# A change to a kernel

A Trainium2 kernel in Tile. Each change is traced through the code before it is run; then its result is given, and at the end why.

## The inputs

From the reference program:

~~~python
D_MODEL = 2048
BATCH = 1
SEQ = 256
DEPTH = 2
GRID_W = 64
HEAD_DIM = 128
NA_HEADS = D_MODEL // HEAD_DIM
NA_WIN_ROWS = 8
NA_WIN_COLS = 16
DIL_GROUPS = ((128, 1), (512, 4), (2048, 16))
DIL_HEADS = 8
ROPE_THETA = 500000.0
ROPE_DIM = HEAD_DIM // 4
D_FF = 4 * D_MODEL
N_MIXERS = 2
BLOCK_Q = 128
EPS = 1e-6
NEG = -1e30
kernel_name = "hybrid_natten_dilated_encoder"
_drawn_inputs = setup_inputs
def setup_inputs(seed: int = 0) -> dict:
    key = jax.random.key(seed)
    ks = jax.random.split(key, 16)
    f32 = jnp.float32
    G = len(DIL_GROUPS)
    def w(k, shape, fan_in):
        return jax.random.normal(k, shape, f32) * (fan_in ** -0.5)
    def gain(k):
        return 1.0 + 0.02 * jax.random.normal(k, (D_MODEL,), f32)
    return {
        "x": jax.random.normal(ks[0], (BATCH, SEQ, D_MODEL), f32),
        "na_norm": gain(ks[1]),
        "na_wqkv": w(ks[2], (D_MODEL, 3 * NA_HEADS * HEAD_DIM), D_MODEL),
        "na_rpb": 0.1 * jax.random.normal(ks[3], (NA_HEADS, 2 * NA_WIN_ROWS - 1, 2 * NA_WIN_COLS - 1), f32),
        "na_wo": w(ks[4], (NA_HEADS * HEAD_DIM, D_MODEL), NA_HEADS * HEAD_DIM),
        "ffn0_norm": gain(ks[5]),
        "ffn0_w1": w(ks[6], (D_MODEL, D_FF), D_MODEL),
        "ffn0_w2": w(ks[7], (D_FF, D_MODEL), D_FF),
        "dil_norm": gain(ks[8]),
        "dil_wqkv": w(ks[9], (D_MODEL, G * 3 * DIL_HEADS * HEAD_DIM), D_MODEL),
        "dil_wo": w(ks[10], (DIL_HEADS * HEAD_DIM, D_MODEL), DIL_HEADS * HEAD_DIM),
        "ffn1_norm": gain(ks[11]),
        "ffn1_w1": w(ks[12], (D_MODEL, D_FF), D_MODEL),
        "ffn1_w2": w(ks[13], (D_FF, D_MODEL), D_FF),
        "final_norm": gain(ks[14]),
    }
def setup_inputs(seed=0):
    import zlib
    import numpy as np
    out = dict(_drawn_inputs(seed))
    spreads = {}
    factors = {'na_norm': 7.214,
     'na_rpb': 2.717,
     'ffn0_norm': 2.935,
     'dil_norm': 8.0,
     'ffn1_norm': 12.824,
     'final_norm': 7.816}
    for name, (base, spread) in spreads.items():
        noise = np.random.default_rng([zlib.crc32(name.encode()), seed]).standard_normal(out[name].shape)
        drawn = base * np.exp(spread * noise) if base else spread * noise
        out[name] = __import__('jax').numpy.asarray(drawn.astype(out[name].dtype))
    for name, factor in factors.items():
        out[name] = (out[name] * factor).astype(out[name].dtype)
    return out
~~~

## The kernel

This version passes the check below.

~~~python
from contextlib import ExitStack
import concourse.bass as bass
import concourse.tile as tile
from concourse import mybir
from concourse.masks import make_identity
from concourse._compat import with_exitstack
F32 = mybir.dt.float32
F32R = mybir.dt.float32r
AF = mybir.ActivationFunctionType
ALU = mybir.AluOpType
AX = mybir.AxisListType
P = 128
T = 256
D = 2048
KT = D // P
NB = D // 512
HD = 128
DFF = 8192
EPS = 1e-6
SCALE = HD ** -0.5
GRID_W = 64
ROWS = T // GRID_W
RPB = 15 * 31
class Step:
    def __init__(self, src, quarters):
        self.src = src
        self.quarters = quarters
        self.evac = []
        self.tasks = [[] for _ in range(4)]
        self.post = []
@with_exitstack
def tile_encoder(ctx: ExitStack, tc: tile.TileContext, ins, out):
    nc = tc.nc
    const = ctx.enter_context(tc.tile_pool(name="const", bufs=1))
    wpool = ctx.enter_context(tc.tile_pool(name="wpool", bufs=3))
    hlpool = ctx.enter_context(tc.tile_pool(name="hlpool", bufs=4))
    big = ctx.enter_context(tc.tile_pool(name="big", bufs=9))
    mid = ctx.enter_context(tc.tile_pool(name="mid", bufs=9))
    tmp = ctx.enter_context(tc.tile_pool(name="tmp", bufs=2))
    small = ctx.enter_context(tc.tile_pool(name="small", bufs=4))
    ps_acc = ctx.enter_context(tc.tile_pool(name="ps_acc", bufs=3, space=bass.MemoryType.PSUM))
    ps_misc = ctx.enter_context(tc.tile_pool(name="ps_misc", bufs=2, space=bass.MemoryType.PSUM))
    ctx.enter_context(tc.manual_schedule())
    x = const.tile([P, 2, D], F32, name="x")
    ident = const.tile([P, P], F32, name="ident")
    make_identity(nc, ident)
    gT = const.tile([P, 4, KT], F32, name="gT")
    namask = const.tile([P, GRID_W], F32, name="namask")
    rope_c = const.tile([32, T], F32, name="rope_c")
    rope_s = const.tile([32, T], F32, name="rope_s")
    x_in = ins["x"].rearrange("(t p) d -> p t d", p=P)
    steps = []
    def load(i):
        if i >= len(steps):
            return
        s = steps[i]
        s.w = wpool.tile([P, 4, 512], F32, name="w", tag="w")
        s.hi, s.lo = [None] * 2, [None] * 2
        if i == 0:
            for u in range(2):
                nc.sync.dma_start(s.w[:, 2 * u:2 * u + 2, :], s.src[:, 2 * u:2 * u + 2, :])
        else:
            nc.sync.dma_start(s.w, s.src)
    def prep(i, u):
        if i >= len(steps):
            return
        s = steps[i]
        hi = hlpool.tile([P, 2, 512], F32R, name="wh", tag="wh")
        lo = hlpool.tile([P, 2, 512], F32R, name="wl", tag="wl")
        part = s.w[:, 2 * u:2 * u + 2, :]
        nc.scalar.copy(hi, part)
        nc.vector.tensor_tensor(out=lo, in0=part, in1=hi.bitcast(F32), op=ALU.subtract)
        s.hi[u], s.lo[u] = hi, lo
    def block(w, k, c):
        return w[4 * k * P:4 * (k + 1) * P, c:c + 512].rearrange("(a p) n -> p a n", p=P)
    def split(dst_hi, dst_lo, src):
        nc.scalar.copy(dst_hi, src)
        nc.vector.tensor_tensor(out=dst_lo, in0=src, in1=dst_hi.bitcast(F32), op=ALU.subtract)
    def gemm_cols(w, col, xT, nk, done):
        acc = {}
        made = []
        for k in range(nk):
            def quarter(s, n, k=k):
                if k == 0:
                    if n % 2 == 0:
                        acc[n // 2] = ps_acc.tile([P, 2, 512], F32, name="acc", tag="acc")
                    js, parts = range(n // 2 * 2, n // 2 * 2 + 2), range(n % 2 * 2, n % 2 * 2 + 2)
                else:
                    js, parts = range(4), (n,)
                for j in js:
                    o = acc[j // 2][:, j % 2, :]
                    cs = slice(j * P, (j + 1) * P)
                    for a in parts:
                        xt = xT[k][:, a]
                        first = k == 0 and a == 0
                        last = k == nk - 1 and a == 3
                        nc.tensor.matmul(o, s.hi[a // 2][:, a % 2, cs], xt.rearrange("p h t -> p (h t)"),
                                         start=first, stop=False)
                        nc.tensor.matmul(o[:, :T], s.lo[a // 2][:, a % 2, cs], xt[:, 0, :],
                                         start=False, stop=last)
            s = Step(block(w, k, col), quarter)
            steps.append(s)
            made.append(s)
        for j in range(2):
            def ev(j=j):
                b = tmp.tile([P, 2, T], F32, name="b", tag="b", bufs=2)
                nc.scalar.copy(b, acc[j][:, :, T:])
                z = tmp.tile([P, 2, T], F32, name="z", tag="z", bufs=2)
                nc.vector.tensor_tensor(out=z, in0=acc[j][:, :, :T], in1=b, op=ALU.add)
                acc[("z", j)] = z
            made[-1].evac.append(ev)
        made[-1].post.append(lambda: done([acc[("z", j)] for j in range(2)]))
        return made
    def gemm_rows(w, col, xT, ks, acc, first_k, last_k):
        made = []
        for k in ks:
            def quarter(s, a, k=k):
                if k == first_k and a == 0:
                    acc[0] = ps_acc.tile([P, 2, 512], F32, name="acc", tag="acc")
                for tb in range(2):
                    o = acc[0][:, tb, :]
                    ts_ = slice(tb * P, (tb + 1) * P)
                    xh, xl = xT[k][:, a, 0, ts_], xT[k][:, a, 1, ts_]
                    wh, wl = s.hi[a // 2][:, a % 2, :], s.lo[a // 2][:, a % 2, :]
                    nc.tensor.matmul(o, xh, wh, start=(k == first_k and a == 0), stop=False)
                    nc.tensor.matmul(o, xh, wl, start=False, stop=False)
                    nc.tensor.matmul(o, xl, wh, start=False, stop=(k == last_k and a == 3))
            s = Step(block(w, k, col), quarter)
            steps.append(s)
            made.append(s)
        return made
    class Norm:
        def __init__(self, n, perm):
            self.n, self.perm = n, perm
            self.xT = [None] * NB
            self.ss = small.tile([P, 2, NB], F32, name="ss", tag="ss", bufs=2)
        def squares(self, c):
            for tb in range(2):
                junk = tmp.tile([P, 512], F32, name="junk", tag="p", bufs=5)
                nc.scalar.activation(junk, x[:, tb, c * 512:(c + 1) * 512], AF.Square,
                                     accum_out=self.ss[:, tb, c:c + 1])
        def transposes(self, c, half):
            self.tp = ps_misc.tile([P, 2, T], F32, name="misc", tag="misc")
            for a in range(2):
                kt = 4 * c + 2 * half + a
                for tb in range(2):
                    nc.tensor.transpose(self.tp[:, a, tb * P:(tb + 1) * P], x[:, tb, kt * P:(kt + 1) * P], ident)
        def parts(self, c, half):
            if half == 0:
                self.xT[c] = big.tile([P, 4, 2, T], F32R, name="xT", tag="big")
            xT = self.xT[c]
            for a in range(2 * half, 2 * half + 2):
                src = self.tp[:, a % 2, :]
                hi, lo = xT[:, a, 0, :], xT[:, a, 1, :]
                if self.perm:
                    src = src.rearrange("p (j s r) -> p r s j", s=4, r=4)
                    hi = hi.rearrange("p (r s j) -> p r s j", s=4, r=4)
                    lo = lo.rearrange("p (r s j) -> p r s j", s=4, r=4)
                g = gT[:, self.n, 4 * c + a:4 * c + a + 1]
                nc.scalar.activation(hi, src, AF.Copy, scale=g)
                if self.perm:
                    gx = tmp.tile([P, T], F32, name="gx", tag="p", bufs=5)
                    nc.vector.tensor_scalar(out=gx.rearrange("p (r s j) -> p r s j", s=4, r=4), in0=src,
                                            scalar1=g, scalar2=None, op0=ALU.mult)
                    nc.vector.tensor_tensor(out=xT[:, a, 1, :], in0=gx, in1=xT[:, a, 0, :].bitcast(F32),
                                            op=ALU.subtract)
                else:
                    nc.vector.scalar_tensor_tensor(out=lo, in0=src, scalar=g, in1=hi.bitcast(F32),
                                                   op0=ALU.mult, op1=ALU.subtract)
        def rstd(self):
            r = rsqrt_mean(self.ss)
            self.r = r
            self.rw = tmp.tile([P, 2, P], F32, name="rw", tag="p", bufs=5)
            nc.vector.tensor_copy(self.rw, r.unsqueeze(2).to_broadcast([P, 2, P]))
        def rows(self):
            self.bc_ps = ps_misc.tile([P, 2, T], F32, name="misc", tag="misc")
            for tb in range(2):
                nc.tensor.matmul(self.bc_ps[:, 0, tb * P:(tb + 1) * P], self.rw[:, tb, :], ident,
                                 start=True, stop=True)
        def rows_out(self):
            self.bc = small.tile([P, T], F32, name="rbc", tag="rbc", bufs=2)
            src, dst = self.bc_ps[:, 0, :], self.bc
            if self.perm:
                src = src.rearrange("p (j s r) -> p r s j", s=4, r=4)
                dst = dst.rearrange("p (r s j) -> p r s j", s=4, r=4)
            nc.vector.tensor_copy(dst, src)
        def cols(self):
            self.r_ps = ps_misc.tile([P, 2, T], F32, name="misc", tag="misc")
            for tb in range(2):
                nc.tensor.matmul(self.r_ps[:, 0, 2 * tb:2 * tb + 2], self.bc[:, tb * P:(tb + 1) * P],
                                 ident[:, 0:2], start=True, stop=True)
        def cols_out(self):
            self.r = small.tile([P, 2], F32, name="rstd", tag="rstd", bufs=2)
            nc.vector.tensor_copy(self.r, self.r_ps[:, 0, 0:4].rearrange("p (t u) -> p t u", u=2)[:, :, 0])
    def rsqrt_mean(ss):
        a = small.tile([P, 2], F32, name="ms", tag="ms", bufs=2)
        nc.vector.tensor_reduce(out=a, in_=ss, op=ALU.add, axis=AX.X)
        nc.vector.tensor_scalar(out=a, in0=a, scalar1=1.0 / D, scalar2=EPS, op0=ALU.mult, op1=ALU.add)
        r = small.tile([P, 2], F32, name="rstd", tag="rstd", bufs=2)
        nc.scalar.sqrt(r, a)
        nc.vector.reciprocal(r, r)
        u = small.tile([P, 2], F32, name="ru", tag="ru", bufs=2)
        nc.vector.tensor_tensor(out=u, in0=r, in1=r, op=ALU.mult)
        nc.vector.tensor_tensor(out=u, in0=u, in1=a, op=ALU.mult)
        nc.vector.tensor_scalar(out=u, in0=u, scalar1=-0.5, scalar2=1.5, op0=ALU.mult, op1=ALU.add)
        nc.vector.tensor_tensor(out=r, in0=r, in1=u, op=ALU.mult)
        return r
    def add_rows(made, col_block, acc, norm, chunk_done):
        cs = slice(col_block * 512, (col_block + 1) * 512)
        for tb in range(2):
            made[-1].evac.append(lambda tb=tb: nc.vector.tensor_tensor(
                out=x[:, tb, cs], in0=x[:, tb, cs], in1=acc[0][:, tb, :], op=ALU.add))
        if norm is not None:
            made[-1].post.append(lambda: norm().squares(col_block))
        if chunk_done is not None:
            chunk_done(made[-1], col_block)
    later = []
    def at(i, pe=None, post=None, quarter=1):
        later.append((i, pe, post, quarter))
    def pending_norm(get):
        def chunk_done(step, c):
            i = steps.index(step)
            for half in range(2):
                at(i + 1, lambda half=half: get().transposes(c, half), lambda half=half: get().parts(c, half),
                   quarter=1 + half)
            if c == NB - 1:
                at(i, None, lambda: get().rstd())
                at(i + 2, lambda: get().rows(), lambda: get().rows_out())
                if get().perm:
                    at(i + 3, lambda: get().cols(), lambda: get().cols_out())
        return chunk_done
    norms = [Norm(0, False), None, None, None]
    n0 = norms[0]
    na_oT = [None] * 4
    rpb = ins["rpb"]
    class NaHeads:
        def __init__(self, c):
            self.c = c
        def load_bias(self, h):
            if h == 0:
                self.bias = big.tile([P, 4, 6, GRID_W], F32, name="bias", tag="big")
            for e in range(2):
                nc.sync.dma_start(self.bias[e * GRID_W:(e + 1) * GRID_W, h],
                                  bass.AP(rpb.tensor, (self.c * 4 + h) * RPB + (5 - e) * 31 - 48,
                                          [[1, GRID_W], [31, 6], [1, GRID_W]]))
        def mask_bias(self):
            v = self.bias.rearrange("p h o c -> p (h o) c")
            nc.vector.tensor_tensor(out=v, in0=v, in1=namask.unsqueeze(1).to_broadcast([P, 24, GRID_W]),
                                    op=ALU.add)
        def qk(self, which):
            t = mid.tile([P, 4, T], F32, name="qk", tag="mid")
            setattr(self, which, t)
            scale = SCALE if which == "q" else 1.0
            def done(zs):
                for j, z in enumerate(zs):
                    nc.vector.scalar_tensor_tensor(
                        out=t[:, 2 * j:2 * j + 2, :], in0=z, scalar=scale,
                        in1=n0.bc.unsqueeze(1).to_broadcast([P, 2, T]), op0=ALU.mult, op1=ALU.mult)
            return done
        def v_out(self, acc):
            self.v = mid.tile([P, 2, 512], F32, name="v", tag="mid")
            for tb in range(2):
                nc.scalar.activation(self.v[:, tb, :], acc[0][:, tb, :], AF.Copy, scale=n0.r[:, tb:tb + 1])
        def s1_pe(self, h):
            s = ps_misc.tile([P, 2, T], F32, name="misc", tag="misc")
            self.s = s
            for tb in range(2):
                nc.tensor.matmul(s[:, tb, :], self.q[:, h, tb * P:(tb + 1) * P], self.k[:, h, :],
                                 start=True, stop=True)
        def s1_post(self, h):
            p = tmp.tile([P, 2, T], F32, name="p", tag="p", bufs=5)
            for tb in range(2):
                nc.vector.tensor_tensor(out=p[:, tb, :].rearrange("p (r c) -> p r c", c=GRID_W),
                                        in0=self.s[:, tb, :].rearrange("p (r c) -> p r c", c=GRID_W),
                                        in1=self.bias[:, h, 2 - 2 * tb:6 - 2 * tb, ::-1], op=ALU.add)
            softmax(p)
            setattr(self, f"p{h}", p)
        def s2_pe(self, h):
            pt = ps_misc.tile([P, 2, T], F32, name="misc", tag="misc")
            self.pt = pt
            p = getattr(self, f"p{h}")
            for kt in range(2):
                for tb in range(2):
                    nc.tensor.transpose(pt[:, kt, tb * P:(tb + 1) * P], p[:, tb, kt * P:(kt + 1) * P], ident)
        def s2_post(self, h):
            t = tmp.tile([P, 2, T], F32, name="pT", tag="p", bufs=5)
            nc.scalar.copy(t, self.pt)
            setattr(self, f"pT{h}", t)
        def s3_pe(self, h):
            o = ps_misc.tile([P, 2, T], F32, name="misc", tag="misc")
            self.o = o
            pT = getattr(self, f"pT{h}")
            for kt in range(2):
                nc.tensor.matmul(o[:, 0, :], self.v[:, kt, h * P:(h + 1) * P], pT[:, kt, :],
                                 start=(kt == 0), stop=(kt == 1))
        def s3_post(self, h):
            if na_oT[self.c] is None:
                na_oT[self.c] = big.tile([P, 4, 2, T], F32R, name="oT", tag="big")
            t = na_oT[self.c]
            split(t[:, h, 0, :], t[:, h, 1, :], self.o[:, 0, :])
    def softmax(p):
        m = small.tile([P, 2], F32, name="m", tag="m")
        nc.vector.tensor_reduce(out=m, in_=p, op=ALU.max, axis=AX.X, negate=True)
        z = small.tile([P, 2], F32, name="sum", tag="sum")
        for tb in range(2):
            nc.scalar.activation(p[:, tb, :], p[:, tb, :], AF.Exp, bias=m[:, tb:tb + 1],
                                 accum_out=z[:, tb:tb + 1])
        nc.vector.reciprocal(z, z)
        for tb in range(2):
            nc.vector.tensor_scalar(out=p[:, tb, :], in0=p[:, tb, :], scalar1=z[:, tb:tb + 1], scalar2=None,
                                    op0=ALU.mult)
    wqkv = ins["na_wqkv"]
    NA_TASKS = ("s1", 0), ("s1", 1), ("s2", 0), ("s1", 2), ("s3", 0), ("s2", 1), ("s1", 3), ("s3", 1), \
        ("s2", 2), ("s3", 2), ("s2", 3), ("s3", 3)
    for c in range(4):
        H = NaHeads(c)
        H.done = {}
        for n, which in enumerate("qk"):
            made = gemm_cols(wqkv, n * D + c * 512, n0.xT, 4, lambda zs, H=H, which=which: H.done[which](zs))
            made[-1].evac.insert(0, lambda H=H, which=which: H.done.__setitem__(which, H.qk(which)))
        i = steps.index(made[0])
        for h in range(4):
            at(i + h, None, lambda H=H, h=h: H.load_bias(h))
        acc = {}
        made = gemm_rows(wqkv, 2 * D + c * 512, n0.xT, range(4), acc, 0, 3)
        made[-1].evac.append(lambda H=H, acc=acc: H.v_out(acc))
        i = steps.index(made[0])
        at(i, None, H.mask_bias)
        for n, (task, h) in enumerate(NA_TASKS):
            at(i + 1 + n, lambda H=H, h=h, task=task: getattr(H, task + "_pe")(h),
               lambda H=H, h=h, task=task: getattr(H, task + "_post")(h))
    def out_rows(w, xT, nk, norm, chunk_done, order=None):
        accs = [{} for _ in range(NB)]
        order = order or [(c, k) for c in range(NB) for k in range(nk)]
        for c, k in order:
            made = gemm_rows(w, c * 512, xT, [k], accs[c], 0, nk - 1)
            if k == nk - 1:
                add_rows(made, c, accs[c], norm, chunk_done)
        return made
    def begin_norm(n, perm):
        norms[n] = Norm(n, perm)
        return pending_norm(lambda: norms[n])
    out_rows(ins["na_wo"], na_oT, 4, lambda: norms[1], begin_norm(1, False),
             [(c, k) for c in range(3) for k in range(3)] + [(c, 3) for c in range(3)] + [(3, k) for k in range(4)])
    def ffn(norm, w1, w2, next_norm, next_done):
        for g in range(4):
            hT = [None] * 4
            for c in range(4):
                def done(zs, c=c, hT=hT):
                    t = hT[c] = big.tile([P, 4, 2, T], F32R, name="hT", tag="big")
                    for z in zs:
                        nc.vector.scalar_tensor_tensor(
                            out=z, in0=z, scalar=0.0, in1=norm.bc.unsqueeze(1).to_broadcast([P, 2, T]),
                            op0=ALU.max, op1=ALU.mult)
                        nc.scalar.activation(z, z, AF.Square)
                    for j, z in enumerate(zs):
                        split(t[:, 2 * j:2 * j + 2, 0, :], t[:, 2 * j:2 * j + 2, 1, :], z)
                gemm_cols(w1, (4 * g + c) * 512, norm.xT, 4, done)
            w2g = w2[g * D:(g + 1) * D, :]
            last = g == 3
            out_rows(w2g, hT, 4, next_norm if last else None, next_done if last else None)
    ffn(norms[1], ins["ffn0_w1"], ins["ffn0_w2"], lambda: norms[2], begin_norm(2, True))
    n2 = norms[2]
    dil_oT = [None] * 2
    rope = {}
    def make_rope():
        dm = mid.tile([P, 2, 512], F32, name="dmask", tag="mid")
        nc.scalar.dma_start(dm, ins["dmask"].rearrange("p (t k) -> p t k", t=2))
        rope["mask"] = dm
        for which, scale in (("q", SCALE), ("k", 1.0)):
            a = tmp.tile([P, T], F32, name="ra", tag="ra" + which, bufs=1)
            b = tmp.tile([32, T], F32, name="rb", tag="rb" + which, bufs=1)
            nc.vector.tensor_scalar(out=a, in0=n2.bc, scalar1=scale, scalar2=None, op0=ALU.mult)
            nc.vector.tensor_tensor(out=b, in0=a[:32], in1=rope_s, op=ALU.mult)
            nc.vector.tensor_tensor(out=a[:32], in0=a[:32], in1=rope_c, op=ALU.mult)
            rope[which] = (a, b)
    SWAP = [(i + 16) % 32 for i in range(32)]
    class DilHeads:
        def __init__(self, hh):
            self.hh = hh
            self.q, self.k, self.v, self.sc = {}, {}, {}, {}
        def qk(self, which, g):
            t = mid.tile([P, 4, T], F32, name="qk", tag="mid")
            getattr(self, which)[g] = t
            def done(zs):
                a, b = rope[which]
                for j, z in enumerate(zs):
                    o = t[:, 2 * j:2 * j + 2, :]
                    nc.vector.tensor_tensor(out=o, in0=z, in1=a.unsqueeze(1).to_broadcast([P, 2, T]), op=ALU.mult)
                    sh = tmp.tile([32, 2, T], F32, name="sh", tag="p", bufs=5)
                    nc.vector.stream_shuffle(sh, z[:32], SWAP)
                    nc.vector.tensor_tensor(out=sh, in0=sh, in1=b.unsqueeze(1).to_broadcast([32, 2, T]),
                                            op=ALU.mult)
                    nc.vector.tensor_tensor(out=o[:32], in0=o[:32], in1=sh, op=ALU.add)
            return done
        def v_out(self, g, acc):
            t = mid.tile([P, 2, 512], F32, name="v", tag="mid")
            self.v[g] = t
            for tb in range(2):
                nc.scalar.activation(t[:, tb, :], acc[0][:, tb, :], AF.Copy, scale=n2.r[:, tb:tb + 1])
        def s1_pe(self, h, g):
            s = ps_misc.tile([P, 2, T], F32, name="misc", tag="misc")
            self.s = s
            n = T if g == 0 else P
            for tb in range(2):
                blk = slice(tb * P, (tb + 1) * P)
                keys = slice(0, T) if g == 0 else blk
                nc.tensor.matmul(s[:, tb, :n], self.q[g][:, h, blk], self.k[g][:, h, keys], start=True, stop=True)
        def s1_post(self, h, g):
            if h % 2 == 0 and g == 0:
                self.sc[h // 2] = big.tile([P, 2, 2, 512], F32, name="sc", tag="big")
            p = self.sc[h // 2][:, h % 2]
            ks = (slice(0, 256), slice(256, 384), slice(384, 512))[g]
            n = T if g == 0 else P
            nc.vector.tensor_tensor(out=p[:, :, ks], in0=self.s[:, :, :n], in1=rope["mask"][:, :, ks], op=ALU.add)
            if g == 2:
                softmax(p)
        def s2_pe(self, h):
            p = self.sc[h // 2][:, h % 2]
            self.pt = [ps_misc.tile([P, 2, T], F32, name="misc", tag="misc") for _ in range(2)]
            for tb in range(2):
                blk = slice(tb * P, (tb + 1) * P)
                for kt in range(2):
                    nc.tensor.transpose(self.pt[0][:, kt, blk], p[:, tb, kt * P:(kt + 1) * P], ident)
                for g in (1, 2):
                    nc.tensor.transpose(self.pt[1][:, g - 1, blk], p[:, tb, (g + 1) * P:(g + 2) * P], ident)
        def s2_post(self, h):
            t = mid.tile([P, 4, T], F32, name="dpT", tag="mid")
            for i in range(2):
                nc.scalar.copy(t[:, 2 * i:2 * i + 2, :], self.pt[i])
            setattr(self, f"pT{h}", t)
        def s3_pe(self, h):
            o = ps_misc.tile([P, 2, T], F32, name="misc", tag="misc")
            self.o = o
            pT = getattr(self, f"pT{h}")
            hs = slice(h * P, (h + 1) * P)
            for kt in range(2):
                nc.tensor.matmul(o[:, 0, :], self.v[0][:, kt, hs], pT[:, kt, :], start=(kt == 0), stop=False)
            for g in (1, 2):
                for tb in range(2):
                    blk = slice(tb * P, (tb + 1) * P)
                    nc.tensor.matmul(o[:, 0, blk], self.v[g][:, tb, hs], pT[:, g + 1, blk], start=False,
                                     stop=(g == 2 and tb == 1))
        def s3_post(self, h):
            if dil_oT[self.hh] is None:
                dil_oT[self.hh] = big.tile([P, 4, 2, T], F32R, name="oT", tag="big")
            t = dil_oT[self.hh]
            src = self.o[:, 0, :].rearrange("p (r s j) -> p j s r", r=4, s=4)
            hi = t[:, h, 0, :].rearrange("p (j s r) -> p j s r", r=4, s=4)
            lo = t[:, h, 1, :].rearrange("p (j s r) -> p j s r", r=4, s=4)
            nc.scalar.copy(hi, src)
            nc.vector.tensor_tensor(out=lo, in0=src, in1=hi.bitcast(F32), op=ALU.subtract)
    wd = ins["dil_wqkv"]
    at(len(steps) + 2, None, make_rope)
    for hh in range(2):
        H = DilHeads(hh)
        H.done = {}
        begins = []
        for g in range(3):
            for n, which in enumerate("qk"):
                made = gemm_cols(wd, g * 3072 + n * 1024 + hh * 512, n2.xT, 4,
                                 lambda zs, H=H, which=which, g=g: H.done[which, g](zs))
                made[-1].evac.insert(0, lambda H=H, which=which, g=g: H.done.__setitem__((which, g), H.qk(which, g)))
            begins.append(steps.index(made[-1]) + 1)
        for g in range(3):
            acc = {}
            made = gemm_rows(wd, g * 3072 + 2048 + hh * 512, n2.xT, range(4), acc, 0, 3)
            made[-1].evac.append(lambda H=H, g=g, acc=acc: H.v_out(g, acc))
        for g in range(3):
            for h in range(4):
                at(begins[g] + 1 + h, lambda H=H, h=h, g=g: H.s1_pe(h, g), lambda H=H, h=h, g=g: H.s1_post(h, g))
        for h in range(4):
            at(begins[2] + 6 + h, lambda H=H, h=h: H.s2_pe(h), lambda H=H, h=h: H.s2_post(h))
            at(begins[2] + 12 + h // 2, lambda H=H, h=h: H.s3_pe(h), lambda H=H, h=h: H.s3_post(h),
               quarter=(1, 3)[h % 2])
    out_rows(ins["dil_wo"], dil_oT, 2, lambda: norms[3], begin_norm(3, False),
             [(0, 0), (1, 0), (0, 1), (1, 1), (2, 0), (2, 1), (3, 0), (3, 1)])
    class Final:
        perm = False
        def __init__(self):
            self.ss = small.tile([P, 2, NB], F32, name="ss", tag="ss", bufs=2)
            self.g = None
        def load(self):
            self.g = big.tile([P, D], F32, name="gf", tag="big")
            nc.scalar.dma_start(self.g, ins["final_norm"].to_broadcast([P, D]))
        def squares(self, c):
            cs = slice(c * 512, (c + 1) * 512)
            Norm.squares(self, c)
            for tb in range(2):
                nc.vector.tensor_tensor(out=x[:, tb, cs], in0=x[:, tb, cs], in1=self.g[:, cs], op=ALU.mult)
        def finish(self):
            r = rsqrt_mean(self.ss)
            o_v = out.rearrange("(t p) d -> p t d", p=P)
            for tb in range(2):
                for half in range(2):
                    hs = slice(half * 1024, (half + 1) * 1024)
                    if half == 0:
                        nc.vector.tensor_scalar(out=x[:, tb, hs], in0=x[:, tb, hs], scalar1=r[:, tb:tb + 1],
                                                scalar2=None, op0=ALU.mult)
                    else:
                        nc.scalar.activation(x[:, tb, hs], x[:, tb, hs], AF.Copy, scale=r[:, tb:tb + 1])
                    nc.sync.dma_start(o_v[:, tb, hs], x[:, tb, hs])
    fin = Final()
    at(len(steps) + 100, None, fin.load)
    ffn(norms[3], ins["ffn1_w1"], ins["ffn1_w2"], lambda: fin, None)
    for i, pe, post, q in later:
        if pe is None:
            steps[i].post.append(post)
        else:
            steps[i].tasks[q].append((pe, post))
    def load_x(c):
        nc.sync.dma_start(x[:, :, c * 512:(c + 1) * 512], x_in[:, :, c * 512:(c + 1) * 512])
    nc.scalar.dma_start(gT, ins["gains"].rearrange("p (n k) -> p n k", k=KT))
    for c in range(3):
        load_x(c)
        load(c)
    load_x(3)
    nc.scalar.dma_start(namask, ins["namask"])
    nc.scalar.dma_start(rope_c, ins["rope_c"])
    nc.scalar.dma_start(rope_s, ins["rope_s"])
    for half in range(2):
        n0.transposes(0, half)
        n0.parts(0, half)
    prep(0, 0)
    prep(0, 1)
    load(3)
    prep(1, 0)
    prep(1, 1)
    load(4)
    for c in range(1, 4):
        for half in range(2):
            steps[c - 1].tasks[1 + half].insert(0, (lambda c=c, half=half: n0.transposes(c, half),
                                                lambda c=c, half=half: n0.parts(c, half)))
        steps[c - 1].post.append(lambda c=c: n0.squares(c - 1))
    steps[2].post.append(lambda: n0.squares(3))
    steps[2].post.append(n0.rstd)
    steps[3].tasks[2].append((n0.rows, n0.rows_out))
    for i, s in enumerate(steps):
        for n in range(4):
            s.quarters(s, n)
            for pe, post in s.tasks[n]:
                pe()
            if n == 1:
                prep(i + 2, 0)
            for pe, post in s.tasks[n]:
                post()
        for f in s.evac:
            f()
        prep(i + 2, 1)
        load(i + 5)
        for f in s.post:
            f()
        s.w = s.hi = s.lo = None
    fin.finish()
_WEIGHTS = ["na_wqkv", "na_wo", "ffn0_w1", "ffn0_w2", "dil_wqkv", "dil_wo", "ffn1_w1", "ffn1_w2"]
def _constants():
    import numpy as np
    c = np.arange(GRID_W)
    start = np.clip(c - 8, 0, GRID_W - 16)
    ok = (c[None, :] >= start[:, None]) & (c[None, :] < start[:, None] + 16)
    na = np.where(ok, 0.0, -1e30).astype(np.float32)[:, ::-1]
    na = np.ascontiguousarray(np.concatenate([na, na], axis=0))
    i = np.arange(T)
    tok = (i // 64) + 4 * ((i // 16) % 4) + 16 * (i % 16)
    dm = np.full((T, 512), -1e30, np.float32)
    dm[:, :256][np.abs(tok[:, None] - tok[None, :]) <= 64] = 0.0
    for tb in range(2):
        q = tok[tb * P:(tb + 1) * P]
        for n, dil in ((0, 4), (1, 16)):
            same = (q[:, None] % dil) == (q[None, :] % dil)
            dm[tb * P:(tb + 1) * P, 256 + n * P:256 + (n + 1) * P][same] = 0.0
    dm = np.ascontiguousarray(dm.reshape(2, P, 512).transpose(1, 0, 2).reshape(P, 1024))
    inv = np.float32(500000.0) ** (-np.arange(0, 32, 2, dtype=np.float32) / np.float32(32))
    ang = tok.astype(np.float32)[None, :] * inv.astype(np.float32)[:, None]
    cos, sin = np.cos(ang).astype(np.float32), np.sin(ang).astype(np.float32)
    return {
        "namask": na,
        "dmask": dm,
        "rope_c": np.ascontiguousarray(np.concatenate([cos, cos], axis=0)),
        "rope_s": np.ascontiguousarray(np.concatenate([-sin, sin], axis=0)),
    }
def kernel(**inputs):
    import numpy as np
    import concourse.bacc as bacc
    from concourse.bass_utils import run_bass_kernel_spmd
    data = {name: np.ascontiguousarray(inputs[name]) for name in _WEIGHTS}
    data["x"] = np.ascontiguousarray(inputs["x"]).reshape(T, D)
    gains = [np.asarray(inputs[n]).reshape(KT, P).T for n in ("na_norm", "ffn0_norm", "dil_norm", "ffn1_norm")]
    data["gains"] = np.ascontiguousarray(np.concatenate(gains, axis=1))
    data["final_norm"] = np.ascontiguousarray(inputs["final_norm"]).reshape(1, D)
    data["rpb"] = np.ascontiguousarray(np.asarray(inputs["na_rpb"])[:, :, ::-1]).reshape(16, RPB)
    data.update(_constants())
    nc = bacc.Bacc("TRN2", target_bir_lowering=False, num_devices=1)
    ins = {
        name: nc.dram_tensor(f"in_{name}_dram", a.shape, mybir.dt.from_np(a.dtype), kind="ExternalInput").ap()
        for name, a in data.items()
    }
    out = nc.dram_tensor("out_0_dram", (T, D), F32, kind="ExternalOutput").ap()
    with tile.TileContext(nc) as tc:
        tile_encoder(tc, ins, out)
    r = run_bass_kernel_spmd(nc, [{f"in_{name}_dram": a for name, a in data.items()}], core_ids=[0])
    return r.results[0]["out_0_dram"].reshape(1, T, D)
~~~

## The check

Each version is built for the chip and then run in the instruction-level simulator with its race detector on. The run must end, and the outputs must be finite and agree with the reference within bounds. A version can fail by a data race, a semaphore race, a deadlock, NaN or inf, wrong values, a read of memory that it has not written, or a refusal by the build. The simulator fills memory that was never written with NaN and refuses most reads of bytes that still belong to an earlier tile. Tile gives a tile its slot at its first write; tiles of one tag take their slots in the order in which the code first writes them, while other ready work may be reordered; a deadlock over slots is found when the kernel is built.

## Change 1, to the kernel above

~~~diff
--- before.py
+++ after.py
@@ -76,6 +76,10 @@
     def split(dst_hi, dst_lo, src):
         nc.scalar.copy(dst_hi, src)
         nc.vector.tensor_tensor(out=dst_lo, in0=src, in1=dst_hi.bitcast(F32), op=ALU.subtract)
+    def three(o, left, right, start, stop):
+        nc.tensor.matmul(o, left[0], right[0], start=start, stop=False)
+        nc.tensor.matmul(o, left[0], right[1], start=False, stop=False)
+        nc.tensor.matmul(o, left[1], right[0], start=False, stop=stop)
     def gemm_cols(w, col, xT, nk, done):
         acc = {}
         made = []
@@ -233,6 +237,14 @@
     n0 = norms[0]
     na_oT = [None] * 4
     rpb = ins["rpb"]
+    def split_v(acc, r):
+        hi = mid.tile([P, 2, 512], F32R, name="v", tag="mid")
+        lo = mid.tile([P, 2, 512], F32R, name="v", tag="mid")
+        for tb in range(2):
+            nc.scalar.activation(hi[:, tb, :], acc[0][:, tb, :], AF.Copy, scale=r[:, tb:tb + 1])
+            nc.vector.scalar_tensor_tensor(out=lo[:, tb, :], in0=acc[0][:, tb, :], scalar=r[:, tb:tb + 1],
+                                           in1=hi[:, tb, :].bitcast(F32), op0=ALU.mult, op1=ALU.subtract)
+        return hi, lo
     class NaHeads:
         def __init__(self, c):
             self.c = c
@@ -248,25 +260,25 @@
             nc.vector.tensor_tensor(out=v, in0=v, in1=namask.unsqueeze(1).to_broadcast([P, 24, GRID_W]),
                                     op=ALU.add)
         def qk(self, which):
-            t = mid.tile([P, 4, T], F32, name="qk", tag="mid")
+            t = [mid.tile([P, 4, T], F32R, name="qk", tag="mid") for _ in range(2)]
             setattr(self, which, t)
             scale = SCALE if which == "q" else 1.0
             def done(zs):
+                for z in zs:
+                    nc.vector.scalar_tensor_tensor(
+                        out=z, in0=z, scalar=scale, in1=n0.bc.unsqueeze(1).to_broadcast([P, 2, T]),
+                        op0=ALU.mult, op1=ALU.mult)
                 for j, z in enumerate(zs):
-                    nc.vector.scalar_tensor_tensor(
-                        out=t[:, 2 * j:2 * j + 2, :], in0=z, scalar=scale,
-                        in1=n0.bc.unsqueeze(1).to_broadcast([P, 2, T]), op0=ALU.mult, op1=ALU.mult)
+                    split(t[0][:, 2 * j:2 * j + 2, :], t[1][:, 2 * j:2 * j + 2, :], z)
             return done
         def v_out(self, acc):
-            self.v = mid.tile([P, 2, 512], F32, name="v", tag="mid")
-            for tb in range(2):
-                nc.scalar.activation(self.v[:, tb, :], acc[0][:, tb, :], AF.Copy, scale=n0.r[:, tb:tb + 1])
+            self.v = split_v(acc, n0.r)
         def s1_pe(self, h):
             s = ps_misc.tile([P, 2, T], F32, name="misc", tag="misc")
             self.s = s
             for tb in range(2):
-                nc.tensor.matmul(s[:, tb, :], self.q[:, h, tb * P:(tb + 1) * P], self.k[:, h, :],
-                                 start=True, stop=True)
+                three(s[:, tb, :], [q[:, h, tb * P:(tb + 1) * P] for q in self.q],
+                      [k[:, h, :] for k in self.k], True, True)
         def s1_post(self, h):
             p = tmp.tile([P, 2, T], F32, name="p", tag="p", bufs=5)
             for tb in range(2):
@@ -283,16 +295,16 @@
                 for tb in range(2):
                     nc.tensor.transpose(pt[:, kt, tb * P:(tb + 1) * P], p[:, tb, kt * P:(kt + 1) * P], ident)
         def s2_post(self, h):
-            t = tmp.tile([P, 2, T], F32, name="pT", tag="p", bufs=5)
-            nc.scalar.copy(t, self.pt)
+            t = [tmp.tile([P, 2, T], F32R, name="pT", tag="p", bufs=5) for _ in range(2)]
+            split(t[0], t[1], self.pt)
             setattr(self, f"pT{h}", t)
         def s3_pe(self, h):
             o = ps_misc.tile([P, 2, T], F32, name="misc", tag="misc")
             self.o = o
             pT = getattr(self, f"pT{h}")
             for kt in range(2):
-                nc.tensor.matmul(o[:, 0, :], self.v[:, kt, h * P:(h + 1) * P], pT[:, kt, :],
-                                 start=(kt == 0), stop=(kt == 1))
+                three(o[:, 0, :], [v[:, kt, h * P:(h + 1) * P] for v in self.v], [t[:, kt, :] for t in pT],
+                      kt == 0, kt == 1)
         def s3_post(self, h):
             if na_oT[self.c] is None:
                 na_oT[self.c] = big.tile([P, 4, 2, T], F32R, name="oT", tag="big")
@@ -380,20 +392,27 @@
             self.hh = hh
             self.q, self.k, self.v, self.sc = {}, {}, {}, {}
         def qk(self, which, g):
-            t = mid.tile([P, 4, T], F32, name="qk", tag="mid")
+            dt = F32R if g == 0 else F32
+            t = [mid.tile([P, 4, T], dt, name="qk", tag="mid") for _ in range(2 if g == 0 else 1)]
             getattr(self, which)[g] = t
             def done(zs):
                 a, b = rope[which]
                 for j, z in enumerate(zs):
-                    o = t[:, 2 * j:2 * j + 2, :]
-                    nc.vector.tensor_tensor(out=o, in0=z, in1=a.unsqueeze(1).to_broadcast([P, 2, T]), op=ALU.mult)
+                    js = slice(2 * j, 2 * j + 2)
+                    o = z if g == 0 else t[0][:, js, :]
                     sh = tmp.tile([32, 2, T], F32, name="sh", tag="p", bufs=5)
                     nc.vector.stream_shuffle(sh, z[:32], SWAP)
                     nc.vector.tensor_tensor(out=sh, in0=sh, in1=b.unsqueeze(1).to_broadcast([32, 2, T]),
                                             op=ALU.mult)
+                    nc.vector.tensor_tensor(out=o, in0=z, in1=a.unsqueeze(1).to_broadcast([P, 2, T]), op=ALU.mult)
                     nc.vector.tensor_tensor(out=o[:32], in0=o[:32], in1=sh, op=ALU.add)
+                    if g == 0:
+                        split(t[0][:, js, :], t[1][:, js, :], z)
             return done
         def v_out(self, g, acc):
+            if g == 0:
+                self.v[g] = split_v(acc, n2.r)
+                return
             t = mid.tile([P, 2, 512], F32, name="v", tag="mid")
             self.v[g] = t
             for tb in range(2):
@@ -405,7 +424,11 @@
             for tb in range(2):
                 blk = slice(tb * P, (tb + 1) * P)
                 keys = slice(0, T) if g == 0 else blk
-                nc.tensor.matmul(s[:, tb, :n], self.q[g][:, h, blk], self.k[g][:, h, keys], start=True, stop=True)
+                q, k = [t[:, h, blk] for t in self.q[g]], [t[:, h, keys] for t in self.k[g]]
+                if g == 0:
+                    three(s[:, tb, :], q, k, True, True)
+                else:
+                    nc.tensor.matmul(s[:, tb, :n], q[0], k[0], start=True, stop=True)
         def s1_post(self, h, g):
             if h % 2 == 0 and g == 0:
                 self.sc[h // 2] = big.tile([P, 2, 2, 512], F32, name="sc", tag="big")
@@ -425,21 +448,23 @@
                 for g in (1, 2):
                     nc.tensor.transpose(self.pt[1][:, g - 1, blk], p[:, tb, (g + 1) * P:(g + 2) * P], ident)
         def s2_post(self, h):
-            t = mid.tile([P, 4, T], F32, name="dpT", tag="mid")
-            for i in range(2):
-                nc.scalar.copy(t[:, 2 * i:2 * i + 2, :], self.pt[i])
-            setattr(self, f"pT{h}", t)
+            t = mid.tile([P, 2, T], F32, name="dpT", tag="mid")
+            hi = mid.tile([P, 2, T], F32R, name="dpT", tag="mid")
+            lo = tmp.tile([P, 2, T], F32R, name="dpTl", tag="p", bufs=5)
+            split(hi, lo, self.pt[0])
+            nc.scalar.copy(t, self.pt[1])
+            setattr(self, f"pT{h}", (hi, lo, t))
         def s3_pe(self, h):
             o = ps_misc.tile([P, 2, T], F32, name="misc", tag="misc")
             self.o = o
-            pT = getattr(self, f"pT{h}")
+            hi, lo, pT = getattr(self, f"pT{h}")
             hs = slice(h * P, (h + 1) * P)
             for kt in range(2):
-                nc.tensor.matmul(o[:, 0, :], self.v[0][:, kt, hs], pT[:, kt, :], start=(kt == 0), stop=False)
+                three(o[:, 0, :], [v[:, kt, hs] for v in self.v[0]], [hi[:, kt, :], lo[:, kt, :]], kt == 0, False)
             for g in (1, 2):
                 for tb in range(2):
                     blk = slice(tb * P, (tb + 1) * P)
-                    nc.tensor.matmul(o[:, 0, blk], self.v[g][:, tb, hs], pT[:, g + 1, blk], start=False,
+                    nc.tensor.matmul(o[:, 0, blk], self.v[g][:, tb, hs], pT[:, g - 1, blk], start=False,
                                      stop=(g == 2 and tb == 1))
         def s3_post(self, h):
             if dil_oT[self.hh] is None:
~~~

### Trace

1. The hunks, in order.
 - `three`: a new helper that issues three matmuls into one output, with start on the first and stop on the last.
 - `split_v`: two F32R tiles of tag "mid" in place of one F32 tile.
 - `NaHeads.qk`: two "mid" tiles per operand, with `z` scaled in place and then split.
 - `NaHeads.v_out` and `s1_pe`: pair operands.
 - `s2_post` and `s3_pe` (NA): `pT` becomes two tiles of tag "p" (bufs=5).
 - `DilHeads.qk`: pairs when g == 0, and the rotation is reordered around `z`.
 - `DilHeads.v_out` and `s1_pe`: pairs for g == 0.
 - `DilHeads.s2_post` and `s3_pe`: `dpT` becomes two "mid" tiles (hi, t) and one "p" tile (lo), and the index `g + 1` becomes `g - 1`.

2. `three`: does the start flag of one half of a bank spoil the other half? `s` is [P,2,256] F32, which is 2 KiB or one bank. The Trainium skill's PSUM page says that a `first_mm` matmul clears written-bits over the whole bank but leaves the data. In `s1_pe` all three matmuls for tb=0 are issued before the start for tb=1, and nothing accumulates onto tb=0 afterwards. In the NA `s3_pe`, kt=0 starts and kt=1 stops on one region. The order of issue closes the question.

3. Operands: every argument of `three` is an F32R tile written as F32R by ScalarE (hi) or VectorE (lo), the same pairing `gemm_rows` already uses. Stationary slices are 128x128 and moving slices are 256 wide. `split(t[0], t[1], self.pt)` gives VectorE one PSUM input and one SBUF input. `split_v` uses `acc[0]` in PSUM, `hi` in SBUF and a [P,1] scalar. VectorE takes at most one PSUM tensor input, and that limit is kept. No illegal operand appears.

4. NA values: `z` is scaled by `n0.bc` and then split, so hi + lo is the former `t`. The dropped lo*lo product is as small as the one that the weight GEMMs drop. The values are sound.

5. NA slots of "mid" (bufs=9), for head group c with base step B=12c. q (2) is written at the post of B+3, k (2) at B+7, and v (2) at the evac of B+11. The last `s1` is task n=6 at i+1+6 = B+15, in quarter 1. The next q is written in the post of B+15, after that read. v is read until `s3` of h=3 at B+20. The next k comes at B+19 (v 2 + q 2 + k 2 = 6), and the next v at B+23. The maximum is 6 of 9.

6. NA slots of "p" (bufs=5): p0 and p1 are live; `s2` 0 frees p0 and adds two, giving 3; `s1` 2 makes 4; `s3` 0 brings it to 2; `s2` 1 gives 3; `s1` 3 gives 4; after that the count falls. A peak of 4 fits. `junk` and `rw` come around the norms and need one at a time, so no cycle is visible in this phase.

7. `DilHeads.qk`: could the in-place rotation read a changed `z`? `stream_shuffle(sh, z[:32], SWAP)` now comes before `out=o, in0=z`, so `sh` takes the raw values even when `o` is `z`. Then `o[:32]` adds `sh`, and the split follows. The result equals the former formula.

8. `s3_pe` index: `s2_pe` puts group g at `self.pt[1][:, g - 1, blk]`, and `t` is a copy of `self.pt[1]`, so `pT[:, g - 1, blk]` names the same data. The group starts at kt=0 over all 256 columns and stops at the last block. It is consistent.

9. "mid" slots in the dilated phase, hh=0, base step S. `begins` is S+8, S+16, S+24. First writes come at:
 - dmask S+2
 - q0 S+3 (2 tiles)
 - k0 S+7 (2 tiles)
 - q1 S+11
 - k1 S+15
 - q2 S+19
 - k2 S+23
 - v0 at the evac of S+27 (2 tiles)
 - v1 at S+31
 - v2 at S+35

 The `s1` tasks sit at S+9..12, S+17..20 and S+25..28. The early peak is dmask 1 + q0 2 + k0 2 + q1 1 = 6. By the end of S+28 all q and k have been read, and 3 remain: dmask, v0 hi, v0 lo.

10. Now `s2`, at `begins[2] + 6 + h` = S+30..S+33, where each `s2_post` first writes `hi` and then `t` in "mid". S+30: 3+2 = 5. S+31: +2 = 7, then v1 makes 8. S+32: `hi` of h=2 takes slot 9, and `t` of h=2 would be the tenth live tile.

11. Can any of the nine be released before that write? Step by step:
 - The four `dpT` tiles of h=0 and h=1 are read by `s3_pe`, placed at `begins[2] + 12 + h // 2` = S+36. `hi` of h=2 waits for S+37.
 - v0 and v1 are read by the same `s3_pe` calls, up to h=3 at S+37.
 - dmask is read in `s1_post` of hh=1, still later.

 `s3_pe(0)` also reads `self.v[g]` for g=2. v2 is first written at S+35 under the same tag, after `t` of h=2 and both `dpT` tiles of h=3. First writes of one tag keep code order, so v2 cannot overtake them.

12. Does reordering of other ready work help? No: `t` of h=2 waits for a slot, the slot waits for `s3_pe`, and `s3_pe` for h=0 waits for v2, which stands behind `t` in the tag. The full demand at S+35 is dmask 1 + v 4 + dpT 8 = 13. The former code needed 1 + 3 + 4 = 8, so 9 slots sufficed there.

13. Remaining place: `lo` under "p" has four live tiles from S+33 to S+37. `sh` for the next q is written at S+39, after those reads, so "p" adds no second cycle. SBUF does not grow, since slot sizes and `bufs` are unchanged ("mid" 4 KiB, "p" 2 KiB).

14. Weighing: PSUM grouping, operands and arithmetic hold. The slot cycle in "mid" at the second `dpT` tile of h=2 is certain on every schedule and is met while slots are assigned, before any value is computed. The forecast is a deadlock over slots, found when the kernel is built.

Verdict before the run: it deadlocks (chance of passing: 3 in 100).

### Result

The version deadlocked.

~~~text
DeadlockException: Deadlock detected!
Tile dpT_10549 (needed by I-10554, InstTensorCopy from kernel.py::455) is waiting for a slot of tag 'mid' of pool 'mid' (bufs=9); all of that tag's slots are held by dmask_9081, dpT_10445, dpT_10446, dpT_10495, dpT_10496, dpT_10550, v_10326, v_10327, v_10513.
Tile w_10571 (needed by I-10572, InstDMACopy from kernel.py::63) is waiting for a slot of tag 'w' (without tag= or offset=, a tile's tag is its name) of pool 'wpool' (bufs=3); all of that tag's slots are held by w_10417, w_10467, w_10520.
Tile misc_10586 (needed by I-10589, InstMatmult from kernel.py::449) is waiting for a slot of tag 'misc' (without tag= or offset=, a tile's tag is its name) of pool 'ps_misc' (bufs=2); all of that tag's slots are held by misc_10536, misc_10585.
If the tiles on a line above must be live at the same time, raise bufs= for their tag or give some of them another tag.
  line 624, in kernel: with tile.TileContext(nc) as tc:
~~~

## Trying a fix

Steps 10 to 12 found this fault: `dpT_10549` is `t` of h=2, `dpT_10550` its `hi`. The other four `dpT`, `v_10326`, `v_10327`, `v_10513` and `dmask_9081` fill 'mid'. One repair is to cut eight half-filled `dpT` slots to four; pairing heads does so without mixing dtypes.

~~~diff
--- before.py
+++ after.py
@@ -449,6 +449,7 @@
                     nc.tensor.transpose(self.pt[1][:, g - 1, blk], p[:, tb, (g + 1) * P:(g + 2) * P], ident)
         def s2_post(self, h):
-            t = mid.tile([P, 2, T], F32, name="dpT", tag="mid")
-            hi = mid.tile([P, 2, T], F32R, name="dpT", tag="mid")
+            if h % 2 == 0:
+                self.dpT = [mid.tile([P, 4, T], dt, name="dpT", tag="mid") for dt in (F32R, F32)]
+            hi, t = [d[:, h % 2 * 2:h % 2 * 2 + 2, :] for d in self.dpT]
             lo = tmp.tile([P, 2, T], F32R, name="dpTl", tag="p", bufs=5)
             split(hi, lo, self.pt[0])
~~~

At S+35 the tag holds dmask 1, v 4 and dpT 4: exactly nine, so v2 gets its slot and `s3_pe` can free the rest before the next q at S+39. Slot size stays 4 KiB and SBUF does not grow. The tag has no spare slot, so one miscounted tile would deadlock again. Four `lo` tiles fit the five slots of "p". The remaining risk is values or a rule that the first deadlock hid, chiefly F32R and F32 matmuls in one group. Chance of passing: 87 in 100.

The patched version passed the check.

The pass confirms that four `dpT` tiles fit "mid" and that F32R and F32 matmuls can share one group here; the patched version was not run on a chip. The patch cures the fault and keeps all of the hi/lo split. The cut to four `dpT` slots was one choice and not the only possible repair: as the message says, a larger `bufs` or another tag for some of the tiles would also serve, where SBUF has room. It gives up separate release: a pair's slots stay held until its second head is read.

## Why change 1 failed

The deciding rule is the check's: tiles of one tag are first written in code order. A tile whose slot waits on a reader therefore blocks every later tile of its tag, even one that the same reader needs. Before the change the rule did no harm: `dpT` took one slot per head and each `v` one, so the peak of 8 in "mid" left a slot free and the last `v` was always written.

On a chip. The build stops while the instructions are being ordered, so no program exists and nothing reaches a chip.

The trace in hindsight. The forecast was right, and by the right cause: steps 10 to 12 hold, and the message bears out the blocked tile and the full tag. The wait on the `v` of g=2, the fourth `v` tile, comes from the code.

One number slips. Step 13 says "four live tiles from S+33 to S+37"; `s3_pe` for heads 0 and 1 sits at S+36, so two are read there and only two last to S+37. The verdict does not rest on it.

The trace did not list the waits on `w` and `misc`, which likely follow from the same blocked copy. Step 6's peak of 4 for "p" in the NA phase is consistent with the pass of the patched version, which keeps those lines. Its words "after that the count falls" are loose: the count goes 2, 3, 1, 2, 0, since `s2` of heads 2 and 3 each raise it again, but it never returns to 4.

To carry over. When a change adds live tiles to a shared tag, as splitting an operand into hi and lo does, count the tag's live tiles at each first write up to the reader that frees them, and check whether that reader also needs a tile first written later in the same tag.
